# A change to a kernel

A Trainium2 kernel in raw Bass. Each change is traced through the code before it is run; then its result is given, and at the end why.

## The inputs

From the reference program:

~~~python
D_MODEL = 1024
BATCH = 1
SEQ = 512
DEPTH = 1
DEC_BATCH = 8
DEC_SEQ = 4
PAST_LEN = 4096
PAGE_SIZE = 128
N_META = 16
EPS = 1e-6
GDN_HEADS = 8
GDN_DK = 64
GDN_DV = 64
CONV_W = 4
GDN_CHUNK = 64
MLA_HEADS = 8
MLA_D_NOPE = 64
MLA_D_ROPE = 32
MLA_D_V = 64
Q_LORA = 384
KV_LORA = 256
ROPE_THETA = 10000.0
Q_BLOCK = 128
D_FF = 4 * D_MODEL
GDN_QK_W = GDN_HEADS * GDN_DK
GDN_V_W = GDN_HEADS * GDN_DV
CONV_CH = 2 * GDN_QK_W + GDN_V_W
MLA_V_W = MLA_HEADS * MLA_D_V
MIX_WIDTH = GDN_V_W + MLA_V_W
IN_SIZES = (CONV_CH, GDN_V_W, GDN_HEADS, GDN_HEADS, Q_LORA, KV_LORA, MLA_D_ROPE)
IN_COLS = CONV_CH + GDN_V_W + 2 * GDN_HEADS + Q_LORA + KV_LORA + MLA_D_ROPE
MLA_SCALE = (MLA_D_NOPE + MLA_D_ROPE) ** -0.5
kernel_name = 'hymba_gdn_mla_step'
_drawn_inputs = setup_inputs
def setup_inputs(seed: int = 0) -> dict:
    key = jax.random.key(seed)
    ks = jax.random.split(key, 24)
    f32 = jnp.float32
    n_pages = PAST_LEN // PAGE_SIZE
    n_used = DEC_BATCH * n_pages
    n_pool = (5 * n_used) // 4
    def nrm(k, shape, scale):
        return jax.random.normal(k, shape, f32) * scale
    def gain(k, shape):
        return 1.0 + 0.1 * jax.random.normal(k, shape, f32)
    page_table = jax.random.permutation(ks[6], n_pool)[:n_used].reshape(DEC_BATCH, n_pages).astype(jnp.int32)
    dt = jnp.exp(jax.random.uniform(ks[10], (DEPTH, GDN_HEADS), f32, math.log(1e-3), math.log(1e-1)))
    dt_bias = dt + jnp.log(-jnp.expm1(-dt))
    a_log = jnp.log(jax.random.uniform(ks[9], (DEPTH, GDN_HEADS), f32, 1.0, 16.0))
    return {
        'x_prompt': nrm(ks[0], (BATCH, SEQ, D_MODEL), 1.0),
        'x_sample': nrm(ks[1], (DEC_BATCH, DEC_SEQ, D_MODEL), 1.0),
        'cache_latent': nrm(ks[2], (DEPTH, n_pool, PAGE_SIZE, KV_LORA), 1.0),
        'cache_krope': nrm(ks[3], (DEPTH, n_pool, PAGE_SIZE, MLA_D_ROPE), 1.0),
        'state_conv': nrm(ks[4], (DEPTH, DEC_BATCH, CONV_W - 1, CONV_CH), 1.0),
        'state_ssm': nrm(ks[5], (DEPTH, DEC_BATCH, GDN_HEADS, GDN_DK, GDN_DV), GDN_DK ** -0.5),
        'page_table': page_table,
        'meta_tokens': nrm(ks[7], (N_META, D_MODEL), 1.0),
        'norm_mix_g': gain(ks[8], (DEPTH, D_MODEL)),
        'w_in': nrm(ks[11], (DEPTH, D_MODEL, IN_COLS), D_MODEL ** -0.5),
        'conv_w': nrm(ks[12], (DEPTH, CONV_W, CONV_CH), CONV_W ** -0.5),
        'a_log': a_log,
        'dt_bias': dt_bias,
        'gdn_norm_g': gain(ks[13], (DEPTH, GDN_DV)),
        'q_norm_g': gain(ks[14], (DEPTH, Q_LORA)),
        'w_q_b': nrm(ks[15], (DEPTH, Q_LORA, MLA_HEADS, MLA_D_NOPE + MLA_D_ROPE), Q_LORA ** -0.5),
        'kv_norm_g': gain(ks[16], (DEPTH, KV_LORA)),
        'w_kv_b': nrm(ks[17], (DEPTH, KV_LORA, MLA_HEADS, MLA_D_NOPE + MLA_D_V), KV_LORA ** -0.5),
        'w_out': nrm(ks[18], (DEPTH, MIX_WIDTH, D_MODEL), MIX_WIDTH ** -0.5),
        'norm_mlp_g': gain(ks[19], (DEPTH, D_MODEL)),
        'w_up': nrm(ks[20], (DEPTH, D_MODEL, D_FF), D_MODEL ** -0.5),
        'w_down': nrm(ks[21], (DEPTH, D_FF, D_MODEL), D_FF ** -0.5),
        'final_norm_g': gain(ks[22], (D_MODEL,)),
    }
def setup_inputs(seed=0):
    import zlib
    import numpy as np
    out = dict(_drawn_inputs(seed))
    spreads = {}
    factors = {'cache_latent': 3.067, 'cache_krope': 5.683, 'q_norm_g': 5.974}
    for name, (base, spread) in spreads.items():
        noise = np.random.default_rng([zlib.crc32(name.encode()), seed]).standard_normal(out[name].shape)
        drawn = base * np.exp(spread * noise) if base else spread * noise
        out[name] = jnp.asarray(drawn.astype(out[name].dtype))
    for name, factor in factors.items():
        out[name] = (out[name] * factor).astype(out[name].dtype)
    return out
~~~

## The kernel

This version passes the check below. Parts that the changes do not touch are left out, as marked.

~~~python
from contextlib import ExitStack
import numpy as np
import concourse.bass as bass
from concourse import mybir
F32 = mybir.dt.float32
F32R = mybir.dt.float32r
I32 = mybir.dt.int32
ALU = mybir.AluOpType
ACT = mybir.ActivationFunctionType
AX_ = mybir.AxisListType.X
P = 128
DM = 1024
DT = DM // P
NP = 528
BS, TS = 8, 4
NS = BS * TS
T = NP + NS
META = 16
# ... lines 19 to 21 left out
H = 8
DK = 64
CH = 16
NU = T // CH
NUP = NP // CH
PAIRS = H // 2
EPS = 1e-6
DN, DR = 64, 32
KV = 256
# ... lines 31 to 33 left out
NPAGE = 32
SCALE = float(DN + DR) ** -0.5
WC = 256
# ... lines 37 to 39 left out
def shape_constants():
# ... lines 41 to 80 left out
    rows = {k: np.ascontiguousarray(v.reshape(H, -1), dtype=np.float32) for k, v in r.items()}
    return big, rows
def blob(parts):
    at, where = 0, {}
# ... lines 85 to 90 left out
VEC = {}
# ... lines 92 to 95 left out
def build(nc, big_at, row_at, a):
# ... lines 97 to 101 left out
    DVE_STEP = steps_in_order("norms_inverted a_abs gates beta_negated rl_diff decay_diff or_sum or_normed "
                              "ql_copied q_padded")
    limit = nc.sbuf_usable_end
    def put(name, shape, dt, at):
        size = int(np.prod(shape[1:])) * 4
        assert at + size <= limit, (name, at + size, limit)
        return nc.alloc_sbuf_tensor_at(name, shape, dt, offset=at), at + (size + 31 & ~31)
    at = nc.sbuf_base + 31 & ~31
    nbig = sum(n for _, n in big_at.values())
    nrow = sum(n for _, n in row_at.values())
    HT, at = put("HT", [P, DT, T], F32, at)
    x_at = at
    XH, at = put("XH", [P, DT, T], F32R, at)
    XL, at = put("XL", [P, DT, T], F32R, at)
# ... lines 116 to 122 left out
    WH[1], at = put("WH1", [P, DT, WC], F32R, at)
    WL[0], at = put("WL0", [P, DT, WC], F32R, at)
    WL[1], at = put("WL1", [P, DT, WC], F32R, at)
    CST, at = put("CST", [P, nbig], F32, at)
# ... lines 127 to 135 stand in the diff
    KQT, r1 = put("KQT", [P, 8, T], F32, r0)
    MIXT, _ = put("MIXT", [P, DT, T], F32, r0)
    XS = [put(f"XS{i}", [P, DM], F32, r0 + i * DM * 4)[0] for i in range(2)]
    GM, at = put("GM", [P, DM], F32, r0 + 2 * DM * 4)
    XR, _ = put("XR", [P, 2, 5], F32, at)
    VBD, r2 = put("VBD", [P, PAIRS, NU, 2, CH], F32, r1)
    XN, _ = put("XN", [P, 5, DM], F32, r2)
    ZG, r3 = put("ZG", [P, PAIRS, T], F32, r2)
    LATT, at = put("LATT", [P, 2, T], F32, r3)
    KROPE, at = put("KROPE", [P, T], F32, at)
    spec_at = at
    SPEC, at = put("SPEC", [P, T], F32, at)
    CQ, at = put("CQ", [P, 3, T], F32, at)
    TAIL, r4 = put("TAIL", [P, 12, 48], F32, at)
    XP, CV = [None, None], [None, None]
    XPW = 3 + NP + BS * 7
# ... lines 152 to 155 left out
    CSN, at = put("CSN", [BS * 3, 12 * P], F32, at)
    CST3, conv_end = put("CST3", [P, 12, BS * 3], F32, at)
    CONVO, _ = put("CONVO", [48, 12 * P], F32, raw_at)
    LNAT, _ = put("LNAT", [P, 5, KV + DR], F32, raw_at + DT * WC * 4)
    at = r4
    AX, ATX, P1, TI, KDX, VB = [], [], [], [], [], []
    for i in range(2):
        for name, held, shape in (("AX", AX, [P, 2, P]), ("ATX", ATX, [P, P]), ("P1_", P1, [P, P]),
                                  ("TI", TI, [P, P]), ("KDX", KDX, [P, P]), ("VB", VB, [P, DK])):
            t, at = put(f"{name}{i}", shape, F32, at)
            held.append(t)
    AB2, at = put("AB2", [P, 2, P], F32, at)
    AB4, at = put("AB4", [P, 2, P], F32, at)
    B8, at = put("B8", [P, P], F32, at)
    P2, at = put("P2", [P, P], F32, at)
    P4, at = put("P4", [P, P], F32, at)
    YB, at = put("YB", [P, DK], F32, at)
    VNX, at = put("VNX", [P, PAIRS, DK], F32, at)
    VNC, at = put("VNC", [P, DK], F32, at)
    OS, at = put("OS", [P, DK], F32, at)
    SD, at = put("SD", [P, PAIRS, DK], F32, at)
    ST, at = put("ST", [P, PAIRS, DK], F32, at)
    gdn_end = at
    ROWS, at = put("ROWS", [H, nrow], F32, r4)
    SCR, at = put("SCR", [H, T], F32, at)
    BROW, at = put("BROW", [H, 3, T], F32, at)
    assert at >= conv_end
    RNR, at = put("RNR", [H, 2, T], F32, at)
    RL, at = put("RL", [P, 7, NU], F32, at)
    EGL, at = put("EGL", [P, PAIRS, NU], F32, at)
    EGLS, at = put("EGLS", [P, PAIRS, BS], F32, at)
    KBD, _ = put("KBD", [P, PAIRS, NU, 2, CH], F32, x_at)
    QBD, _ = put("QBD", [P, PAIRS, NU, 2, CH], F32, x_at + DT * T * 4)
    GW, _ = put("GW", [P, 2, NU, CH], F32, tmp_at)
    SS, at = put("SS", [P, PAIRS, BS, DK], F32, w_at)
    OR, at = put("OR", [P, NU + 1, DK], F32, at)
    W1, at = put("W1", [P, 4, DK], F32, at)
    W2, at = put("W2", [P, 4, PAIRS, DK], F32, at)
    RED, at = put("RED", [P, DK], F32, at)
    AB1C, at = put("AB1C", [P, 3, NU, CH], F32, at)
    assert at <= w_at + 4 * DT * WC * 4
    ORQ, _ = put("ORQ", [P, NU, DK], F32, x_at + DT * T * 4)
    QT, _ = put("QT", [96, H, T], F32, x_at)
    KT, _ = put("KT", [96, H, T], F32, x_at + DT * T * 4)
    VN, at = put("VN", [P, 5, H * 64], F32, r1)
    QRT, at = put("QRT", [P, T], F32, at)
    PR, PT = [None, None], [None, None]
    PR[0], at = put("PR0", [P, NP], F32, at)
    PR[1], at = put("PR1", [P, NP], F32, at)
    assert at <= r2
    PT[0], at = put("PT0", [P, 5, P], F32, r2)
    PT[1], at = put("PT1", [P, 5, P], F32, at)
# ... lines 208 to 222 stand in the diff
    SME, at = put("SME", [P, 2, 4], F32, at)
    ML, at = put("ML", [P, 2, 4], F32, at)
    WVB, at = put("WVB", [P, 2, H * 64], F32, max(at, gdn_end))
# ... lines 226 to 246 stand in the diff
    AR = [None, None]
    AR[0], at = put("AR0", [P, T], F32, at)
    AR[1], at = put("AR1", [P, T], F32, at)
    YO, _ = put("YO", [P, 5, DM], F32, r1)
    GF, at = put("GF", [P, DM], F32, r0)
    YR, at = put("YR", [P, 2, 5], F32, at)
    YTILES = [(META + P * i, P) for i in range(4)] + [(NP, NS)]
    N_STORES = 5 * 2 + 2 + 1 + BS + 2 + PAIRS
# ... lines 255 to 258 left out
    with ctx:
        made = {}
        def sem(name):
            if name not in made:
                made[name] = ctx.enter_context(nc.semaphore(name))
            return made[name]
        def ps(name, shape, dt=F32):
            return ctx.enter_context(nc.psum_tensor(name, shape, dt))
        PS = ps("PS", [P, 8, 512])
# ... lines 268 to 270 left out
        def vecs(name, k=0, rows=P):
            o, _ = VEC[name]
            return VECS[0:rows, o + k:o + k + 1]
        class Chain:
            def __init__(self, eng, name):
                self.eng, self.sem, self.n = eng, sem(name), 0
            def __call__(self, ins):
                self.n += 1
                ins.then_inc(self.sem, 1)
                self.eng.wait_ge(self.sem, self.n)
# ... lines 281 to 294 stand in the diff
        headmask = cst("headmask")
        block = ctx.enter_context(nc.Block())
        @block.sync
        def _(sp):
            sp.dma_start(ident, a["big"][:, 0:P]).then_inc(sem("ident_in"), 16)
            for i in range(5):
                n = min(P, T - P * i)
                sp.dma_start(XN[0:n, i, :], a["hin"][P * i:P * i + n, :]).then_inc(sem(f"x_in{i}"), 16)
                if i == 0:
                    sp.dma_start(GM[:, :], a["gmix"]).then_inc(sem("gm_in"), 16)
            sp.dma_start(VECS[:, :], a["vec"]).then_inc(sem("vec_in"), 16)
            def load_weights(w):
                if w >= 2:
                    sp.wait_ge(sem("w_split"), w - 1)
                sp.dma_start(RAW[w % 2][:, :, :], a["w_stream"][w]).then_inc(sem(f"w_in{w % 2}"), 16)
            load_weights(0)
            sp.dma_start(CST[:, P:], a["big"][:, P:]).then_inc(sem("cst_in"), 16)
            sp.dma_start(CSN[:, :], a["cstate"]).then_inc(sem("cstate_in"), 16)
            for w in range(1, N_IN):
                load_weights(w)
                if w == 8:
                    sp.wait_ge(sem("silu_done"), 12)
                    sp.dma_start(ROWS[:, :], a["rows"]).then_inc(sem("rows_in"), 16)
            sp.wait_ge(sem("tile_done"), 22)
            sp.wait_ge(sem("lat_done"), 2)
            sp.dma_start(PG[:, :], a["pages"].broadcast_to([P, BS * NPAGE])).then_inc(sem("pages_in"), 16)
            sp.dma_start(SS[:, :, :, :], a["sstate"]).then_inc(sem("ss_in"), 16)
            out = [0]
            def store(dst, src):
                sp.dma_start(dst, src).then_inc(sem("stored"), 16)
                out[0] += 16
            sp.wait_ge(sem("lat_rows"), 5)
            for i in range(5):
                n = min(P, NP - P * i)
                store(a["lat_p"][P * i:P * i + n, :], LNAT[0:n, i, 0:KV])
                store(a["kr_p"][P * i:P * i + n, :], LNAT[0:n, i, KV:KV + DR])
            store(a["lat_s"], LNAT[16:48, 4, 0:KV])
            store(a["kr_s"], LNAT[16:48, 4, KV:KV + DR])
            sp.wait_ge(sem("conv_rows"), 3)
            store(a["conv_p"], CONVO[13:16, :])
            for b in range(BS):
                store(a["conv_s"][b], CONVO[16 + 4 * b + 1:16 + 4 * b + 4, :])
            sp.wait_ge(sem("stored"), out[0])
            sp.dma_start(WQ[:, :, :, :], a["wq"]).then_inc(sem("wq_in"), 16)
            sp.dma_start(WKB[:, :, :], a["wkb"]).then_inc(sem("wkb_in"), 16)
            sp.wait_ge(sem("compact"), 3)
            sp.dma_start(WVB[:, :, :], a["wvb"]).then_inc(sem("wvb_in"), 16)
            sp.wait_ge(sem("st_done"), NUP + 1)
            for par in range(2):
                rows = slice(64 * par, 64 * par + 64)
                store(a["ssm_p"][:, par].rearrange("p k v -> k p v"), ST[rows, :, :])
            sp.wait_ge(sem("ss_done"), 2)
            for p in range(PAIRS):
                store(a["ssm_s"][:, p].rearrange("b q k v -> (q k) b v"), SS[:, p, :, :])
            assert out[0] == 16 * N_STORES
# ... lines 350 to 359 stand in the diff
                    sp.wait_ge(sem("res_added"), DT)
                    sp.dma_start(GF[:, :], a["gfin"]).then_inc(sem("gf_in"), 16)
            for i, (_, n) in enumerate(YTILES):
                sp.wait_ge(sem("y_rows"), i + 1)
                sp.dma_start(a["y_p"][P * i:P * i + P, :] if i < 4 else a["y_s"], YO[0:n, i, :])                    .then_inc(sem("y_stored"), 16)
            sp.wait_ge(sem("y_stored"), 16 * len(YTILES))
            sp.wait_ge(sem("stored"), out[0])
        @block.tensor
        def _(pe):
            def token_transposes(i, src, banks, signal):
                n = min(P, T - P * i)
                for g in range(2):
                    for d in range(4):
                        last = pe.transpose(PS[:, banks[g], P * d:P * d + n],
                                            src[0:n, P * (4 * g + d):P * (4 * g + d + 1)], ident[0:n, 0:n])
# ... lines 375 to 402 left out
            def spread_norm(i):
                pe.wait_ge(sem("rows_in"), 16)
                pe.wait_ge(sem("dve_step"), DVE_STEP["norms_inverted"])
# ... lines 406 to 411 left out
            def gates_to_columns():
                pe.wait_ge(sem("rows_in"), 16)
                pe.wait_ge(sem("dve_step"), DVE_STEP["gates"])
# ... lines 415 to 487 left out
                    pe.wait_ge(sem("dve_step"), DVE_STEP["beta_negated"])
# ... lines 489 to 545 left out
            def kv(u):
                if u >= 1:
                    pe.wait_ge(sem("kv_copied"), u)
                for p in range(PAIRS):
                    rows = slice(32 * p, 32 * p + 32)
# ... lines 551 to 625 left out
            for h in range(H):
                if h == 3:
                    pe.wait_ge(sem("dve_step"), DVE_STEP["or_normed"])
# ... lines 629 to 653 left out
            def new_scores(g):
                if g == 0:
                    pe.wait_ge(sem("dve_step"), DVE_STEP["q_padded"])
# ... lines 657 to 662 left out
                pe.matmul(PS[:, 7, 0:NS], QRF[:, g, :], KRN4[:, :], start=False, stop=True).then_inc(sem("new_sc"), 1)
            def new_transposes(g):
                pe.wait_ge(sem("new_exp"), g + 1)
                pe.transpose(PS[0:NS, 5, 0:P], PE_[0][:, 0:NS], ident).then_inc(sem("new_pt"), 1)
            def new_values(g):
# ... lines 668 to 670 left out
                pe.matmul(PS[:, 6, 0:KV], PTE[0][0:NS, 0, :], CNEW[:, :], start=True, stop=True)                  .then_inc(sem("new_pv"), 1)
# ... lines 672 to 683 left out
            pe.wait_ge(sem("dve_step"), DVE_STEP["ql_copied"])
# ... lines 685 to 708 left out
            def transposes(n):
# ... lines 710 to 718 left out
                pe.transpose(PS[0:META, 7, 0:nq], p[0:nq, 0:META], ident[0:nq, 0:nq]).then_inc(sem("pt_mm"), 1)
# ... lines 720 to 737 left out
            for n in range(len(STEPS) + 1):
                if n < len(STEPS):
                    transposes(n)
                if n + 3 < len(STEPS):
                    scores(n + 3)
# ... lines 743 to 803 stand in the diff
                    for c in range(2):
                        last = pe.transpose(PS[:, 5, P * (2 * c + g):P * (2 * c + g) + P], ACC[:, g, P * c:P * c + P],
                                            ident)
                last.then_inc(sem("pe_step"), 1)
                pe.wait_ge(sem("act_step"), ACT_STEP["ol_copied"])
                for h in range(H):
                    for c in range(2):
                        rhs = OLT[:, c, :, :].rearrange("p g (b h t) -> p g b h t", b=4, h=H)[:, :, :, h, :]
# ... lines 812 to 857 left out
        def _(act):
# ... lines 859 to 869 left out
            def weights_high(w):
# ... lines 871 to 873 left out
                act.activation(WH[w % 2][:, :, :], RAW[w % 2][:, :, :], ACT.Copy).then_inc(sem("w_high"), 1)
# ... lines 875 to 881 left out
            for i in range(6):
                if i < 5:
# ... lines 884 to 890 left out
                    act.activation(XR[0:n, 0, i:i + 1], XR[0:n, 0, i:i + 1], ACT.Sqrt, scale=1.0 / DM,
                                   bias=EPST[0:n, 0:1]).then_inc(sem("x_root"), 1)
                for k in (2 * i - 2, 2 * i - 1):
                    if k >= 0:
                        act.wait_ge(sem("xt_done"), k + 1)
                        act.activation(four_tiles(k, XH), transposed(k % 4, k // 2), ACT.Copy).then_inc(sem("high"), 1)
# ... lines 897 to 899 left out
            act.activation(CST3[:, :, :], PS[:, 6, 0:288].rearrange("p (m k) -> p m k", m=12),
                           ACT.Copy).then_inc(sem("act_step"), 1)
            act.wait_ge(sem("act_step"), ACT_STEP["cstate_copied"])
            def silu_out(m):
# ... lines 904 to 906 left out
                else:
                    if m == 8:
                        act.wait_ge(sem("vbd_zero"), 1)
                    for par in range(2):
                        rows = slice(64 * par, 64 * par + 64)
# ... lines 912 to 931 left out
                act.wait_ge(sem("dve_step"), DVE_STEP["a_abs"])
# ... lines 933 to 993 left out
            act.activation(RL[:, 0:3, :], PS[:, 0, 0:3 * NU].rearrange("p (x u) -> p x u", x=3),
                           ACT.Copy).then_inc(sem("act_step"), 1)
            act.wait_ge(sem("dve_step"), DVE_STEP["rl_diff"])
            link(act.activation(RL[:, 3, :], RL[:, 1, :], ACT.Exp))
            act.activation(RL[:, 5, :], RL[:, 5, :], ACT.Exp).then_inc(sem("act_step"), 1)
            act.wait_ge(sem("pe_step"), PE_STEP["egl_mm"])
            act.activation(EGL[:, :, :], PS[:, 1, 0:PAIRS * NU].rearrange("p (x u) -> p x u", x=PAIRS), ACT.Exp)
            act.activation(EGLS[:, :, :], PS[:, 1, 256:256 + PAIRS * BS].rearrange("p (x u) -> p x u", x=PAIRS),
                           ACT.Exp).then_inc(sem("act_step"), 1)
# ... lines 1003 to 1009 left out
            act.wait_ge(sem("dve_step"), DVE_STEP["decay_diff"])
            act.activation(GW[:, :, :, :], GW[:, :, :, :], ACT.Exp, scale=-1.0).then_inc(sem("act_step"), 1)
            for i in range(5):
                n = min(P, T - P * i)
                act.wait_ge(sem("lat_t"), i + 1)
                act.activation(LNAT[0:n, i, :], PS[0:n, 4 + i % 2, 0:KV + DR], ACT.Copy).then_inc(sem("lat_rows"), 1)
            for g in range(3):
                act.wait_ge(sem("conv_t"), g + 1)
                act.activation(CONVO[:, 512 * g:512 * g + 512], PS[0:48, 1 + g, :], ACT.Copy).then_inc(sem("conv_rows"), 1)
            def copy_ab2(u):
# ... lines 1020 to 1022 left out
                act.activation(AB2[:, :, :], PS[:, 0, 0:2 * P].rearrange("p (x n) -> p x n", x=2),
                               ACT.Copy).then_inc(sem("ab2_copied"), 1)
            def copy_ab4(u):
# ... lines 1026 to 1028 left out
                act.activation(AB4[:, :, :], PS[:, 2, 0:2 * P].rearrange("p (x n) -> p x n", x=2),
                               ACT.Copy).then_inc(sem("ab4_copied"), 1)
            def copy_b8(u):
# ... lines 1032 to 1034 left out
                act.activation(B8[:, :], PS[:, 2, 0:P], ACT.Copy).then_inc(sem("b8_copied"), 1)
            def copy_kv(u):
# ... lines 1037 to 1040 left out
                act.activation(VB[u % 2][:, :], PS[:, 3, P:P + DK], ACT.Copy,
                               scale=RL[:, 0, u:u + 1]).then_inc(sem("kv_copied"), 1)
            def scale_qs(u):
                act.wait_ge(sem("qs_mm"), u + 1)
                act.activation(OS[:, :], PS[:, 7, 0:DK], ACT.Copy, scale=RL[:, 3, u:u + 1]).then_inc(sem("os_done"), 1)
# ... lines 1046 to 1058 left out
            act.wait_ge(sem("dve_step"), DVE_STEP["or_sum"])
            act.activation(RL[:, 0, :], RL[:, 0, :], ACT.Sqrt, scale=1.0 / DK, bias=EPSC).then_inc(sem("act_step"), 1)
# ... lines 1061 to 1065 left out
            for h in range(H):
                if h == 4:
                    act.wait_ge(sem("gdn_out"), 5)
                    act.wait_ge(sem("pe_step"), PE_STEP["cnew_t"])
                    act.activation(CNEW[:, :], PS[0:NS, 2, 0:KV], ACT.Copy).then_inc(sem("act_step"), 1)
# ... lines 1071 to 1076 left out
                act.activation(KT[DN:DN + DR, h, :], KROPE[0:DR, :], ACT.Copy).then_inc(sem("k_copied"), 1)
# ... lines 1078 to 1081 left out
            def new_copy(g):
                act.wait_ge(sem("new_pt"), g + 1)
                act.activation(PTE[0][0:NS, 0, :], PS[0:NS, 5, 0:P], ACT.Copy).then_inc(sem("new_ptc"), 1)
            for i, (k0, n) in enumerate(KBLOCKS):
                act.wait_ge(sem("v_nat"), i + 1)
                act.activation(VN[0:n, i, :], PS[0:n, i % 4, :], ACT.Copy).then_inc(sem("v_copied"), 1)
# ... lines 1088 to 1093 left out
            def exps(n):
# ... lines 1095 to 1100 left out
                src = PS[:, 2 * (n % 3):2 * (n % 3) + 2, :].rearrange("p b n -> p (b n)")
                act.activation(PR[n % 2][0:nq, 0:META + P * i], src[0:nq, 512 - META:512 + P * i], ACT.Exp,
                               bias=sx[:, 1:2], scale=SCALE, accum_out=sx[:, 2:3]).then_inc(sem("exp_done"), 1)
            def copy_pt(n):
# ... lines 1105 to 1109 left out
                if i:
                    act.activation(PT[n % 2][:, 0:i, 0:nq],
                                   PS[:, 6, 0:P * i].rearrange("p (k q) -> p k q", q=P)[:, :, 0:nq], ACT.Copy)
                act.activation(PT[n % 2][0:META, 4, 0:nq], PS[0:META, 7, 0:nq], ACT.Copy).then_inc(sem("pt_copied"), 1)
            exps(0)
            exps(1)
            for n in range(len(STEPS)):
# ... lines 1117 to 1146 stand in the diff
            weights_high(N_IN)
            act.wait_ge(sem("pe_step"), PE_STEP["ol_t"])
            act.activation(OLT[:, :, :, :], PS[:, 5, :].rearrange("p (c g q) -> p c g q", c=2, g=2),
                           ACT.Copy).then_inc(sem("act_step"), 1)
            act.wait_ge(sem("pe_step"), PE_STEP["os_mm"])
            act.activation(MIXT[:, PAIRS:DT, NP:T], PS[:, 6, 0:4 * NS].rearrange("p (x t) -> p x t", x=PAIRS),
                           ACT.Copy).then_inc(sem("act_step"), 1)
            act.wait_ge(sem("act_step"), ACT_STEP["os_copied"])
            for d in range(PAIRS, DT):
                act.activation(XH[:, d, META:], MIXT[:, d, META:], ACT.Copy).then_inc(sem("high"), 1)
            for w in (1, 2):
                weights_high(N_IN + w)
            for d in range(DT):
                act.wait_ge(sem("res_added"), d + 1)
                act.activation(NH[:, d, META:], HT[:, d, META:], ACT.Copy, scale=vecs("g_mlp", d)).then_inc(sem("high"), 1)
# ... lines 1162 to 1166 left out
            def a_high(g, j):
# ... lines 1168 to 1170 left out
                act.activation(AH[:, j, META:], AR[j % 2][:, META:], ACT.Copy).then_inc(sem("a_high"), 1)
# ... lines 1172 to 1181 left out
            for i, (_, n) in enumerate(YTILES):
# ... lines 1183 to 1189 left out
                act.activation(YR[0:n, 0, i:i + 1], YR[0:n, 0, i:i + 1], ACT.Sqrt, scale=1.0 / DM,
                               bias=EPST[0:n, 0:1]).then_inc(sem("y_root"), 1)
        @block.vector
        def _(dve):
# ... lines 1194 to 1202 left out
            def invert(name):
                dve.wait_ge(sem("root"), ROOT[name])
                cols = slice(META if name == "mlp" else 0, T)
                dve.reciprocal(RSTD[:, cols], RSTD[:, cols]).then_inc(sem("rstd"), 1)
                dve.wait_ge(sem("rstd"), ROOT[name])
            def invert_norms():
                dve.wait_ge(sem("act_step"), ACT_STEP["rn_root"])
                link(dve.reciprocal(RNR[:, :, :], RNR[:, :, :]))
                dve.tensor_scalar(RNR[:, 0, :], RNR[:, 0, :], DK ** -0.5, None, ALU.mult).then_inc(sem("dve_step"), 1)
# ... lines 1212 to 1235 left out
            def gates_abs():
                dve.wait_ge(sem("act_step"), ACT_STEP["a_biased"])
                link(dve.tensor_scalar(BROW[:, 2, :], SCR[:, :], -1.0, None, ALU.mult))
                dve.tensor_tensor(BROW[:, 2, :], BROW[:, 2, :], SCR[:, :], ALU.max).then_inc(sem("dve_step"), 1)
            def gates_sums():
# ... lines 1241 to 1252 left out
                last.then_inc(sem("dve_step"), 1)
                dve.tensor_scalar(SCR[:, :], BROW[:, 0, :], -1.0, None, ALU.mult).then_inc(sem("dve_step"), 1)
# ... lines 1255 to 1313 left out
            dve.tensor_tensor(RL[:, 5, :], RL[:, 2, :], RL[:, 1, :], ALU.subtract).then_inc(sem("dve_step"), 1)
# ... lines 1315 to 1330 left out
            dve.tensor_scalar(GW[:, 0, :, :], GW[:, 0, :, :], 0.0, None, ALU.max).then_inc(sem("dve_step"), 1)
# ... lines 1332 to 1343 left out
            for j in range(4):
                rows = slice(32 * j, 32 * j + 32)
# ... lines 1346 to 1460 left out
            dve.tensor_reduce(RL[:, 0, :], ORQ[:, :, :], AX_, ALU.add).then_inc(sem("dve_step"), 1)
# ... lines 1462 to 1464 left out
            dve.tensor_tensor(OR[:, 0:NU, :], OR[:, 0:NU, :], RL[:, 0, :].unsqueeze(2).broadcast_to([P, NU, DK]),
                              ALU.mult).then_inc(sem("dve_step"), 1)
            rope = cst("rope")
            def gate_outputs(b):
# ... lines 1469 to 1471 left out
                for u2 in range(2):
                    nq = 4 if b < 4 else 2 - u2
                    for par in range(2):
                        src, dst = slice(64 * u2, 64 * u2 + 64), slice(64 * par, 64 * par + 64)
                        o = PS[src, O_BANKS[b], :].rearrange("p (q x y t) -> p x q y t", q=4, x=PAIRS,
                                                             y=2)[:, :, 0:nq, par, :]
                        cols = [t[dst, 0:PAIRS, P * b:].rearrange("p x (u t) -> p x u t", t=CH)
# ... lines 1479 to 1481 left out
            for h in range(H):
# ... lines 1483 to 1485 left out
                for (c, n), b in zip(LATE, (2 * (h % 2), 2 * (h % 2) + 1)):
                    dve.tensor_tensor(QT[DN:DN + DR, h, c:c + n], PS[64:96, b, 0:n], rope[64:96, c:c + n], ALU.mult)
                    last = dve.tensor_tensor(QRT[64:96, c:c + n], PS[96:128, b, 0:n], rope[96:128, c:c + n], ALU.mult)
                link(last)
                dve.tensor_tensor(QT[DN:DN + DR, h, META:], QT[DN:DN + DR, h, META:], QRT[64:96, META:],
# ... lines 1491 to 1495 left out
            for c in range(2):
                src = PS[:, 1, 256 * c:256 * c + 256].rearrange("p (h g b t) -> p g b h t", h=H, g=2, b=4)
                for g in range(2):
                    for b in range(4):
                        last = dve.tensor_copy(QF[:, g, c, 32 * b:32 * b + 32].rearrange("p (h t) -> p h t", h=H),
                                               src[:, g, b])
            last.then_inc(sem("dve_step"), 1)
# ... lines 1503 to 1509 stand in the diff
                dve.wait_ge(sem("new_sc"), g + 1)
                o, _ = big_at["newmask"]
                link(dve.tensor_tensor(PS[:, 7, 0:NS], PS[:, 7, 0:NS], CST[:, o + NS * g:o + NS * g + NS], ALU.add))
                link(dve.tensor_reduce(ML[:, g, 0:1], PS[:, 7, 0:NS], AX_, ALU.max))
                dve.tensor_scalar(ML[:, g, 3:4], ML[:, g, 0:1], -SCALE, None, ALU.mult).then_inc(sem("new_max"), 1)
                dve.wait_ge(sem("new_pv"), g + 1)
                dve.tensor_copy(ACC[:, g, :], PS[:, 6, 0:KV]).then_inc(sem("new_acc"), 1)
            causal = cst("causal")
            def maxima(n):
# ... lines 1519 to 1523 left out
                src = PS[:, 2 * (n % 3):2 * (n % 3) + 2, :].rearrange("p b n -> p (b n)")
                c = 512 - META if i == 0 else 512 + P * (i - 1)
                diagonal = src[0:nq, c:c + nq]
                link(dve.tensor_tensor(diagonal, diagonal, causal[0:nq, 0:nq], ALU.add))
                sx = SMX[0:nq, n % 3, :]
                link(dve.tensor_reduce(sx[:, 0:1], src[0:nq, 512 - META:512 + P * i], AX_, ALU.max))
                dve.tensor_scalar(sx[:, 1:2], sx[:, 0:1], -SCALE, None, ALU.mult).then_inc(sem("pmax_done"), 1)
# ... lines 1531 to 1538 left out
            def prompt_out(n):
# ... lines 1540 to 1542 left out
                rows = slice(64 * (h % 2), 64 * (h % 2) + 64)
                dve.tensor_copy(MIXT[rows, PAIRS + h // 2, q0:q0 + nq], PS[64:128, 7, 0:nq]).then_inc(sem("po_copied"), 1)
# ... lines 1545 to 1547 left out
            for n in range(len(STEPS)):
                if n + 1 < len(STEPS):
                    scale_p(n + 1)
                if n + 3 < len(STEPS):
                    maxima(n + 3)
# ... lines 1553 to 1566 stand in the diff
                dve.tensor_scalar(s[:, 1:2], s[:, 1:2], -SCALE, None, ALU.mult).then_inc(sem("ce_max"), 1)
            def accumulate(n):
# ... lines 1569 to 1585 stand in the diff
                                  ALU.mult).then_inc(sem("acc_scaled"), 1)
            for d in range(DT):
                dve.wait_ge(sem("high"), HALF0["out"] + d + 1)
                low(XL[:, d, META:], MIXT[:, d, META:], XH[:, d, META:]).then_inc(sem("split"), 1)
                if d == PAIRS - 1:
# ... lines 1591 to 1644 left out
        def _(pool):
# ... lines 1646 to 1656 left out
            def own_parts(u):
# ... lines 1658 to 1664 left out
                pool.tensor_tensor(P1[u % 2][:, :], AX[u % 2][:, 0, :], ident, ALU.add).then_inc(sem("p1_done"), 1)
# ... lines 1666 to 1677 left out
            pool.memset(QRF[:, :, :], 0.0).then_inc(sem("q_zeroed"), 1)
            def gather(n):
                for b in range(4):
                    pool.indirect_dma_start(CN[n % 4][b][:, :, :].rearrange("p r d -> p (r d)"), None, KEYS,
                                            bass.IndirectOffsetOnAxis(IDX[:, 4 * n + b:4 * n + b + 1], 0))\
                        .then_inc(sem(f"cn_in{n % 4}_{b}"), 16)
            pool.wait_ge(sem("idx_done"), 1)
            pool.wait_ge(sem("o_t"), 5)
            pool.wait_ge(sem("stored"), 16 * N_STORES)
            gather(0)
            pool.wait_ge(sem("pe_step"), PE_STEP["ql_mm"])
            gather(1)
# ... lines 1690 to 1705 stand in the diff
    def chunks(w):
        return w.reshape(DT, P, -1, WC).transpose(2, 1, 0, 3)
    def columns(v):
        return v.reshape(-1, P).T
    w = w_in[0]
    q_at = 2048 + 2 * H
    r_at = q_at + QL + KV
    zero = np.zeros((DM, 24), w.dtype)
    special = [w[:, r_at:r_at + DR], w[:, r_at + 16:r_at + DR], w[:, r_at:r_at + 16], w[:, 2048:2056], zero,
# ... lines 1715 to 1720 left out
    wq = np.concatenate([wq, wq[..., DN + 16:], wq[..., DN:DN + 16]], -1)
# ... lines 1722 to 1745 left out
def kernel(**inputs):
# ... lines 1747 to 1749 left out
    big, rows = shape_constants()
# ... lines 1751 to 1760 left out
~~~

## The check

Each version is built for the chip and then run in the instruction-level simulator with its race detector on. The run must end, and the outputs must be finite and agree with the reference within bounds. A version can fail by a data race, a semaphore race, a deadlock, NaN or inf, wrong values, a read of memory that it has not written, or a refusal by the build. The simulator fills memory that was never written with NaN and refuses most reads of bytes that still belong to an earlier tile.

## Change 1, to the kernel above

~~~diff
--- before.py
+++ after.py
@@ -127,9 +127,10 @@
     VECS, at = put("VECS", [P, NVEC], F32, at)
     tmp_at = at
     TMP, at = put("TMP", [P, 2, T], F32, at)
-    PG, idx_at = put("PG", [P, BS * NPAGE], I32, at)
-    IDX, _ = put("IDX", [P, BS * NPAGE // 4], I32, idx_at)
+    PG, _ = put("PG", [P, BS * NPAGE], I32, at)
     RSTD, at = put("RSTD", [P, T], F32, at)
+    IDX, _ = put("IDX", [P, BS * NPAGE // 4], I32, at - BS * NPAGE)
+    QXR, _ = put("QXR", [P, 2, P], F32, at - BS * NPAGE - 2 * P * 4)
     EPST, at = put("EPST", [P, 1], F32, at)
     EPSC = EPST[:, 0:1]
     r0 = at
@@ -208,15 +209,14 @@
     SMX, at = put("SMX", [P, 3, 4], F32, at)
     KRN4, at = put("KRN4", [P, NS], F32, at)
     CNEW, at = put("CNEW", [NS, KV], F32, at)
-    OLT, at = put("OLT", [P, 2, 2, P], F32, at)
     assert at <= r3
     WQ, at = put("WQ", [P, 3, H, P], F32, raw_at)
     WKB, at = put("WKB", [P, 2, H * DN], F32, at)
     assert at <= w_at
-    KRN, PE_, PTE = [], [], []
+    PE_, PTE = [], []
     at = r4
     for i in range(2):
-        for name, held, shape in (("KRN", KRN, [P, 4, 4, DR]), ("PE", PE_, [P, 512]), ("PTE", PTE, [P, 4, P])):
+        for name, held, shape in (("PE", PE_, [P, 512]), ("PTE", PTE, [P, 4, P])):
             t, at = put(f"{name}{i}", shape, F32, at)
             held.append(t)
     ACC, at = put("ACC", [P, 2, KV], F32, at)
@@ -226,21 +226,19 @@
     wvb_end = at
     QF, at = put("QF", [P, 2, 2, P], F32, spec_at)
     QRF, at = put("QRF", [P, 2, P], F32, at)
+    QX, at = put("QX", [P, 2, 8, P], F32, at)
     assert at <= r4
     rows_of = 4 * (KV + DR) * 4
     cn_at = [[x + rows_of * b for b in range(4)] for x in (w_at, w_at + 4 * rows_of, x_at + 4 * rows_of, r1)]
     cn_at[1][3] = wvb_end
     CN = [[put(f"CN{i}_{b}", [P, 4, KV + DR], F32, cn_at[i][b])[0] for b in range(4)] for i in range(4)]
     assert cn_at[1][2] + rows_of <= w_at + 4 * DT * WC * 4
-    CT, at = [None] * 9, x_at
-    for i in range(9):
-        CT[i], at = put(f"CT{i}", [P, 512], F32, at)
-    assert at <= x_at + 4 * 4 * (KV + DR) * 4
+    xt_at = [[x_at + rows_of * b for b in range(4)], [tmp_at, r1 + 4 * rows_of, r3, wvb_end + rows_of]]
+    XT = [[put(f"XT{i}_{b}", [P, 4, KV + DR], F32, xt_at[i][b])[0] for b in range(4)] for i in range(2)]
+    OLT, at = put("OLT", [P, 2, 2, P], F32, r3 + rows_of)
+    assert at <= spec_at
     WKBT, at = put("WKBT", [DN, H, KV], F32, w_at + 4 * 4 * (KV + DR) * 4)
     assert at <= w_at + 4 * DT * WC * 4
-    CT_BANKS = (0, 1, 2, 7)
-    CT_DVE = {0: 1, 2: 2, 4: 3, 6: 4}
-    CT_ACT = {1: 1, 3: 2, 5: 3, 7: 4, 8: 5}
     NH, at = put("NH", [P, DT, T], F32R, r1)
     NL, at = put("NL", [P, DT, T], F32R, at)
     AH, AL = XH, XL
@@ -281,14 +279,6 @@
         SQ0 = {"qk": 0, "cq": 8, "ckv": 11, "mlp": 13}
         ROOT = {"cq": 1, "ckv": 2, "mlp": 3}
         HALF0 = {"out": 10, "mlp": 18}
-        def wait_copied(eng, n, u):
-            if u in CT_DVE:
-                eng.wait_ge(sem("ct_dve"), 4 * n + CT_DVE[u])
-            else:
-                eng.wait_ge(sem("ct_act"), 5 * n + CT_ACT[u])
-        def wait_scored(eng, n, u):
-            if n >= 0:
-                eng.wait_ge(sem("ct_used"), 3 * n + (1 if u < 4 else 2 if u < 8 else 3))
         def norm_banks(i):
             return (4, 5) if i == 0 or i % 2 else (6, 7)
         ident, ones = cst("ident"), cst("ones")
@@ -350,10 +340,18 @@
             sp.wait_ge(sem("o_t"), 5)
             sp.wait_ge(sem("stored"), out[0])
             sp.dma_start(WKBT[:, :, :], a["wkbt"]).then_inc(sem("wkbt_in"), 16)
+            sp.wait_ge(sem("dve_step"), DVE_STEP["q_padded"])
+            for i in range(4):
+                for l in range(4):
+                    for g in range(2):
+                        sp.dma_start(QX[32 * i:32 * i + 32, g, l::4, :], QF[32 * l:32 * l + 32, g, :, :])\
+                            .then_inc(sem("qx_in"), 16)
+                if i:
+                    sp.dma_start(QXR[32 * i:32 * i + 32, :, :], QXR[0:32, :, :]).then_inc(sem("qx_in"), 16)
             sp.wait_ge(sem("k_mm"), H)
             load_weights(N_IN)
             sp.wait_ge(sem("ce_pv"), 15)
-            sp.wait_ge(sem("ct_used"), 16 * 3)
+            sp.wait_ge(sem("xs_done"), 16)
             for w in range(N_IN + 1, NW):
                 load_weights(w)
                 if w == N_IN + N_OUT + 3:
@@ -743,61 +741,44 @@
                 if n >= 1:
                     prompt_values(n - 1)
             pe.wait_ge(sem("po_copied"), len(STEPS))
-            def cache_transposes(n, u):
-                x = 9 * n + u
-                if x >= 4:
-                    wait_copied(pe, (x - 4) // 9, (x - 4) % 9)
-                if u == 8:
-                    pe.wait_ge(sem("kr_packed"), n + 1)
-                elif u < 4:
-                    pe.wait_ge(sem(f"cn_in{n % 4}_{u}"), 16 * (n // 4 + 1))
-                for j in range(4):
-                    src = CN[n % 4][u % 4][:, j, P * (u // 4):P * (u // 4) + P] if u < 8 else KRN[n % 2][:, j, :, :]
-                    last = pe.transpose(PS[:, CT_BANKS[x % 4], P * j:P * j + P], src, ident)
-                last.then_inc(sem("ct_mm"), 1)
-            def cache_scores(n, c):
-                if c == 0 and n >= 2:
-                    pe.wait_ge(sem("ce_exp"), n - 1)
-                g, bank = n // 8, 3 + n % 2
-                for b in range(4):
-                    wait_copied(pe, n, 4 * c + b)
-                for b in range(4):
-                    last = pe.matmul(PS[32 * b:32 * b + 32, bank, :], QF[:, g, c, 32 * b:32 * b + 32], CT[4 * c + b][:, :],
-                                     start=(c == 0), stop=False)
-                last.then_inc(sem("ct_used"), 1)
-            def cache_rope_scores(n):
-                wait_copied(pe, n, 8)
-                pe.matmul(PS[:, 3 + n % 2, :], QRF[:, n // 8, :], CT[8][:, :], start=False,
-                          stop=True).then_inc(sem("ct_used"), 1)
+            def cache_scores(n):
+                if n == 0:
+                    pe.wait_ge(sem("qx_in"), 16 * 35)
+                else:
+                    pe.wait_ge(sem("ce_exp"), n)
+                pe.wait_ge(sem("xt_made"), 4 * n + 4)
+                g = n // 8
+                for m in range(9):
+                    for r in range(4):
+                        rows = slice(32 * r, 32 * r + 32)
+                        for b in range(4):
+                            cols = slice(32 * b, 32 * b + 32)
+                            q = QX[rows, g, m, cols] if m < 8 else QXR[rows, g, cols]
+                            last = pe.matmul(PS[cols, r, 0:P], q, XT[n % 2][b][rows, :, 32 * m:32 * m + 32],
+                                             start=(m == 0), stop=(m == 8))
+                last.then_inc(sem("xs_done"), 1)
             def cache_p(n):
                 pe.wait_ge(sem("ce_exp"), n + 1)
-                if n >= 1:
-                    pe.wait_ge(sem("ce_ptc"), n)
+                if n >= 2:
+                    pe.wait_ge(sem("ce_ptc"), n - 1)
                 for j in range(4):
-                    last = pe.transpose(PS[:, 5, P * j:P * j + P], PE_[n % 2][:, P * j:P * j + P], ident)
+                    last = pe.transpose(PS[:, 4 + n % 2, P * j:P * j + P], PE_[n % 2][:, P * j:P * j + P], ident)
                 last.then_inc(sem("ce_pt"), 1)
             def cache_values(n):
                 pe.wait_ge(sem("ce_ptc"), n + 1)
-                if n >= 1:
-                    pe.wait_ge(sem("acc_done"), n)
+                if n >= 2:
+                    pe.wait_ge(sem("acc_done"), n - 1)
                 for j in range(4):
                     for b in range(4):
-                        last = pe.matmul(PS[32 * b:32 * b + 32, 6, 0:KV], PTE[n % 2][:, j, 32 * b:32 * b + 32],
+                        last = pe.matmul(PS[32 * b:32 * b + 32, 6 + n % 2, 0:KV], PTE[n % 2][:, j, 32 * b:32 * b + 32],
                                          CN[n % 4][b][:, j, 0:KV], start=(j == 0), stop=(j == 3))
                 last.then_inc(sem("ce_pv"), 1)
             for n in range(17):
-                for u in range(9):
-                    if n < 16:
-                        cache_transposes(n, u)
-                    if n >= 1 and u == 1:
-                        cache_scores(n - 1, 1)
-                        cache_rope_scores(n - 1)
-                    if n < 16 and u == 5:
-                        cache_scores(n, 0)
-                    if n >= 1 and u == 6:
-                        cache_p(n - 1)
-                    if n >= 1 and u == 8:
-                        cache_values(n - 1)
+                if n < 16:
+                    cache_scores(n)
+                if n >= 1:
+                    cache_p(n - 1)
+                    cache_values(n - 1)
             def sample_outputs():
                 for g in range(2):
                     pe.wait_ge(sem("acc_scaled"), g + 1)
@@ -1117,30 +1098,26 @@
                 copy_pt(n)
                 if n + 2 < len(STEPS):
                     exps(n + 2)
-            def cache_copy(n, u):
-                act.wait_ge(sem("ct_mm"), 9 * n + u + 1)
-                wait_scored(act, n - 1, u)
-                act.activation(CT[u][:, :], PS[:, CT_BANKS[(9 * n + u) % 4], :], ACT.Copy).then_inc(sem("ct_act"), 1)
             def cache_exp(n):
                 act.wait_ge(sem("ce_max"), n + 1)
                 if n >= 2:
                     act.wait_ge(sem("ce_pt"), n - 1)
                 s = SME[:, n % 2, :]
                 act.activation(s[:, 3:4], s[:, 0:1], ACT.Exp, scale=SCALE)
-                act.activation(PE_[n % 2][:, :], PS[:, 3 + n % 2, :], ACT.Exp, bias=s[:, 1:2], scale=SCALE,
+                src = PS[:, 0:4, 0:P].rearrange("p a (j k) -> p j a k", j=4)
+                act.activation(PE_[n % 2][:, :].rearrange("p (j a k) -> p j a k", j=4, a=4), src, ACT.Exp,
+                               bias=s[:, 1:2], scale=SCALE,
                                accum_out=s[:, 2:3]).then_inc(sem("ce_exp"), 1)
             for n in range(17):
-                for u in range(9):
-                    if n < 16 and u in CT_ACT:
-                        cache_copy(n, u)
-                    if n >= 1 and u == 4:
-                        cache_exp(n - 1)
-                    if n >= 1 and u == 7:
-                        act.wait_ge(sem("ce_pt"), n)
-                        if n >= 3:
-                            act.wait_ge(sem("ce_pv"), n - 2)
-                        act.activation(PTE[(n - 1) % 2][:, :, :], PS[:, 5, :].rearrange("p (j q) -> p j q", j=4),
-                                       ACT.Copy).then_inc(sem("ce_ptc"), 1)
+                if n >= 1:
+                    act.wait_ge(sem("ce_pt"), n)
+                    if n >= 3:
+                        act.wait_ge(sem("ce_pv"), n - 2)
+                    act.activation(PTE[(n - 1) % 2][:, :, :],
+                                   PS[:, 4 + (n - 1) % 2, :].rearrange("p (j q) -> p j q", j=4),
+                                   ACT.Copy).then_inc(sem("ce_ptc"), 1)
+                if n < 16:
+                    cache_exp(n)
             for d in range(PAIRS):
                 act.activation(XH[:, d, META:], MIXT[:, d, META:], ACT.Copy).then_inc(sem("high"), 1)
             act.wait_ge(sem("ce_pv"), 16)
@@ -1503,7 +1480,9 @@
             for g in range(2):
                 for b in range(4):
                     c0 = NP + 16 * g + 4 * b
-                    last = dve.tensor_copy(QRF[32 * b:32 * b + 32, g, 32 * b:32 * b + 32].rearrange(
+                    dve.tensor_copy(QRF[32 * b:32 * b + 32, g, 32 * b:32 * b + 32].rearrange(
+                        "p (h t) -> p h t", h=H), QT[DN:DN + DR, :, c0:c0 + TS])
+                    last = dve.tensor_copy(QXR[0:32, g, 32 * b:32 * b + 32].rearrange(
                         "p (h t) -> p h t", h=H), QT[DN:DN + DR, :, c0:c0 + TS])
             last.then_inc(sem("dve_step"), 1)
             for g in range(2):
@@ -1553,14 +1532,16 @@
                 if n >= 1:
                     prompt_out(n - 1)
             prompt_out(len(STEPS) - 1)
-            def cache_copy(n, u):
-                dve.wait_ge(sem("ct_mm"), 9 * n + u + 1)
-                wait_scored(dve, n - 1, u)
-                dve.tensor_copy(CT[u][:, :], PS[:, CT_BANKS[(9 * n + u) % 4], :]).then_inc(sem("ct_dve"), 1)
+            def cache_turn(n, b):
+                dve.wait_ge(sem(f"cn_in{n % 4}_{b}"), 16 * (n // 4 + 1))
+                if n >= 2:
+                    dve.wait_ge(sem("xs_done"), n - 1)
+                dve.transpose(XT[n % 2][b][:, :, :].rearrange("p j d -> p (j d)"),
+                              CN[n % 4][b][:, :, :].rearrange("p j d -> p (j d)")).then_inc(sem("xt_made"), 1)
             def cache_max(n):
                 g, s = n // 8, SME[:, n % 2, :]
-                dve.wait_ge(sem("ct_used"), 3 * n + 3)
-                link(dve.tensor_reduce(s[:, 1:2], PS[:, 3 + n % 2, :], AX_, ALU.max))
+                dve.wait_ge(sem("xs_done"), n + 1)
+                link(dve.tensor_reduce(s[:, 1:2], PS[:, 0:4, 0:P], mybir.AxisListType.XY, ALU.max))
                 link(dve.tensor_tensor(s[:, 1:2], s[:, 1:2], ML[:, g, 0:1], ALU.max))
                 link(dve.tensor_tensor(s[:, 0:1], ML[:, g, 0:1], s[:, 1:2], ALU.subtract))
                 link(dve.tensor_copy(ML[:, g, 0:1], s[:, 1:2]))
@@ -1569,17 +1550,17 @@
                 g, s = n // 8, SME[:, n % 2, :]
                 dve.wait_ge(sem("ce_pv"), n + 1)
                 link(dve.scalar_tensor_tensor(ML[:, g, 1:2], ML[:, g, 1:2], s[:, 3:4], s[:, 2:3], ALU.mult, ALU.add))
-                dve.scalar_tensor_tensor(ACC[:, g, :], ACC[:, g, :], s[:, 3:4], PS[:, 6, 0:KV], ALU.mult,
+                dve.scalar_tensor_tensor(ACC[:, g, :], ACC[:, g, :], s[:, 3:4], PS[:, 6 + n % 2, 0:KV], ALU.mult,
                                          ALU.add).then_inc(sem("acc_done"), 1)
                 dve.wait_ge(sem("acc_done"), n + 1)
-            for n in range(17):
-                for u in range(9):
-                    if n < 16 and u in CT_DVE:
-                        cache_copy(n, u)
-                    if n >= 1 and u == 3:
+            for n in range(18):
+                for b in range(4):
+                    if n < 16:
+                        cache_turn(n, b)
+                    if 1 <= n < 17 and b == 2:
                         cache_max(n - 1)
-                    if n >= 1 and u == 8:
-                        accumulate(n - 1)
+                    if n >= 2 and b == 1:
+                        accumulate(n - 2)
             for g in range(2):
                 link(dve.reciprocal(ML[:, g, 2:3], ML[:, g, 1:2]))
                 dve.tensor_scalar(ACC[:, g, :], ACC[:, g, :], ML[:, g, 2:3], None,
@@ -1690,16 +1671,9 @@
             pool.wait_ge(sem("pv_done"), len(STEPS))
             gather(2)
             gather(3)
-            for n in range(16):
-                if n >= 2:
-                    pool.wait_ge(sem("ct_mm"), 9 * (n - 1))
-                for b in range(4):
-                    pool.wait_ge(sem(f"cn_in{n % 4}_{b}"), 16 * (n // 4 + 1))
-                    last = pool.tensor_copy(KRN[n % 2][:, :, b, :], CN[n % 4][b][:, :, KV:KV + DR])
-                last.then_inc(sem("kr_packed"), 1)
-                if 1 <= n < 13:
-                    pool.wait_ge(sem("ce_pv"), n)
-                    gather(n + 3)
+            for n in range(1, 13):
+                pool.wait_ge(sem("ce_pv"), n)
+                gather(n + 3)
 def laid_out(x_prompt, x_sample, cache_latent, cache_krope, state_conv, state_ssm, page_table, meta_tokens,
              norm_mix_g, w_in, conv_w, a_log, dt_bias, gdn_norm_g, q_norm_g, w_q_b, kv_norm_g, w_kv_b, w_out,
              norm_mlp_g, w_up, w_down, final_norm_g):
~~~

### Trace

1. The diff, hunk by hunk.
- IDX moves to the last 256 bytes of RSTD; QXR (1024 bytes) is new just before it; PG stays at RSTD's start.
- OLT leaves the r2 area; KRN is dropped, so PE_, PTE, ACC, SME, ML and WVB move down.
- QX is new after QRF; XT[2][4] replaces CT; OLT goes to `r3 + rows_of`.
- The `ct_*` helpers go. Sync gains 35 DMAs on `qx_in` and waits for `xs_done` 16.
- PE: scores go to banks 0-3 by row tile, P transposes to banks 4/5, values to 6/7.
- ACT: `cache_exp` reads four banks; the PTE copy alternates banks.
- DVE: copies QXR, turns CN with `dve.transpose`, reduces over XY, accumulates one trip later.
- Pool: no packing; gathers only.

2. RSTD area. RSTD is 2240 bytes: PG at 0..1024, QXR at 960..1984, IDX at 1984..2240. Does QXR destroy PG? Only PG's last 64 bytes, with QXR written at q_padded. The PG-to-IDX arithmetic is in left-out lines, so its order against that copy is not visible; the printed lines show no fault. XT1_0 covers `tmp_at`..+4608, that is TMP (4480) and 128 bytes of PG. It misses QXR and IDX. RSTD's next printed use is "mlp", downstream of `acc_scaled`.

3. Other placements. `rows_of` = 4608.
- QX: QF 2048 + QRF 1024 + QX 8192 = 11264. From `spec_at` to `r4`: SPEC 2240 + CQ 6720 + TAIL 2304 = 11264. The assert holds exactly.
- XT[0]: `x_at`..+18432, abutting CN[2].
- XT1_1: r1+18432..23040, that is r2+512..5120. PT0 and PT1 end at r2+5120, so SMX, KRN4 and CNEW are untouched.
- XT1_2: r3..+4608, over LATT and 128 bytes of KROPE. OLT then ends at r3+6656, below `spec_at` = r3+6720.
- PE_/PTE/ACC/SME/ML take 10304 bytes from r4, and gdn_end is r4+14080. WVB therefore spans 14080..18176, CN1_3 ends at 22784 and XT1_3 at r4+27392.

The limit and CST's size are not printed, so the total cannot be formed.

4. Are the old tenants finished? DVE reaches `cache_turn(0, 0)` only after `prompt_out(len(STEPS) - 1)`, which follows the last prompt values. QT, KT, PT, VN and LATT reads on PE precede those values. XT[1] is first written a trip later. QX is written by Sync after q_padded; CQ's consumers fed QT before it, and TAIL's reader chain was awaited with `conv_rows` 3. ACC no longer overlaps ST, which was being stored. WVB starts 320 bytes lower, at gdn_end, hence clear of the GDN tiles from AX to ST.

5. Does QX hold the right rows? `QX[32 * i:..., g, l::4, :]` selects m = l and l+4, shape [32, 2, 128]. The source `QF[32 * l:..., g, :, :]` is [32, 2, 128] over c. So m = 4c+l, and latent row 128c+32l+d equals 32m+d. All four quadrants get it. QXR is filled on partitions 0..31 for both g and all 128 columns, and copied to three more quadrants. DMAs: 4·4·2 + 3 = 35, and PE waits `16 * 35`, the full total; no partial count is used. The last DVE copy carries the q_padded increment, after the QRF copies in that FIFO.

6. The turn. The Trainium skill states that a DVE transpose works as independent 32×32 blocks, SBUF to SBUF. Columns 288j+32m..+32 are one block, since 288 = 9·32. Then XT[32r+d, j, 32m+k] = CN[32r+k, j, 32m+d]. The moving operand `XT[...][rows, :, 32 * m:32 * m + 32]` is [32, 4, 32], so N = 128; K = 32 with both operands at 32r, output at 32b. m = 8 is columns 256..287, the rope part. Output bank r holds j·32+k. ACT's `"p a (j k) -> p j a k"` writes 128j+32a+k, the partition order that `cache_values` needs.

7. PSUM groups. Could row tiles collide? Row tile r writes only bank r, and column tiles b occupy separate quadrants. Each bank×quadrant has one `start=(m == 0)` followed by eight accumulations. No open group shares a zero region with another.

8. First trips. DVE trip 0: four turns, `xt_made` 4. PE `cache_scores(0)` gives `xs_done` 1. DVE trip 1: turns 0-2, `cache_max(0)` gives `ce_max` 1, then turn 3 brings `xt_made` to 8. ACT trip 0: `cache_exp(0)`, `ce_exp` 1. PE trip 1: scores(1), `xs_done` 2; `cache_p(0)`, `ce_pt` 1; values(0) wait for `ce_ptc` 1, which ACT trip 1 supplies before it waits for `ce_max` 2. DVE trip 2: turns 0 and 1 (`xs_done` 1 met), `accumulate(0)` on `ce_pv` 1, then max(1) on `xs_done` 2. No cycle.

9. Middle trip, n = 8. scores(8) waits `ce_exp` 8 and `xt_made` 36. turn(8) waits `xs_done` 7, which is scores(6), the last reader of XT[0]. values(8) in bank 6 wait `acc_done` 7, which is accumulate(6), the last reader of bank 6. cache_p(8) in bank 4 waits `ce_ptc` 7, copy 6. PTE and PE_ reuse is held by `ce_pv` and `ce_pt`.

Can SME be overwritten too soon, now that accumulation lags? accumulate(n) runs in DVE trip n+2; cache_max(n+2) runs in trip n+3, and exp(n+2) waits for it. ACT's exp(n) reads precede cache_max(n+2), because scores(n+2) waits `ce_exp` n+2. ML's running sums still go in order of n.

10. Gathers. `gather(n + 3)` after `ce_pv` n rewrites slot (n−1)%4. values(n−1) have finished, and its turn finished before scores(n−1). Trip 12 issues gather(15). PE has lost its own `cn_in` wait, but `xt_made` follows DVE's wait on it for the same tile. Each `cn_in` value is awaited before the next gather into that slot.

11. Last trips. DVE trip 16 does accumulate(14) and max(15), trip 17 accumulate(15). ACT then writes XH d 0..3 over XT[0]: its `ce_pt` 16 comes after scores(15) on PE, hence after scores(14). XL is written after accumulate(15). Sync's `xs_done` 16 replaces `ct_used` 48. Banks 5 and 6 in `sample_outputs` follow `acc_scaled`.

12. Legality. DVE and ACT may read several PSUM banks at once, and GpSimd touches no PSUM. `l::4` slices and an XY reduction are the least familiar forms; the printed lines do not contradict them. The Trainium skill does not say whether a DVE transpose takes fp32, but gives no limit on it.

13. Weighing. No fault was found in ordering, indices or coverage. The riskiest new access is `cache_turn` rewriting XT[n % 2], closed by `dve.wait_ge(sem("xs_done"), n - 1)`. What remains is the unsummed SBUF limit for XT1_3 and the build's view of the new operand forms. The forecast is a pass.

Verdict before the run: it passes the check (chance of passing: 77 in 100).

### Result

The version passed the check. It also gave the right result on a Trainium2 chip.

## Why change 1 passed

A near version failed with a data race:

~~~text
PsumBankConflict: PSUM bank conflict (core 0): PE WRITE(PS) and the earlier Activation READ(PS) both use PSUM bank 0, partitions 0-31, and nothing orders them: the earlier instruction is Activation instruction #549 and engine PE is only synchronized with Activation instructions through #547.
Prior Instruction I-11727 : ACT Activation out=[dt.float32@PE0_141_set:[[512, 128], [1, 512]], dt.float32@SME_146_set+2:[[8, 128], [1, 1]]] in=[dt.float32@PS_set:[[4096, 128], [32, 4], [512, 4], [1, 32]], dt.float32@SME_146_set+1:[[8, 128], [1, 1]], 0.10206207261596575, 0] func=ActivationFunctionType.Exp  update:S[ce_exp]++1
[cut]
~~~

From that version to this one:

~~~diff
--- before.py
+++ after.py
@@ -745,8 +745,8 @@
                 if n == 0:
                     pe.wait_ge(sem("qx_in"), 16 * 35)
-                if n >= 2:
-                    pe.wait_ge(sem("ce_exp"), n - 1)
+                else:
+                    pe.wait_ge(sem("ce_exp"), n)
                 pe.wait_ge(sem("xt_made"), 4 * n + 4)
-                g, c = n // 8, P * (n % 2)
+                g = n // 8
                 for m in range(9):
                     for r in range(4):
@@ -755,5 +755,5 @@
                             cols = slice(32 * b, 32 * b + 32)
                             q = QX[rows, g, m, cols] if m < 8 else QXR[rows, g, cols]
-                            last = pe.matmul(PS[cols, r, c:c + P], q, XT[n % 2][b][rows, :, 32 * m:32 * m + 32],
+                            last = pe.matmul(PS[cols, r, 0:P], q, XT[n % 2][b][rows, :, 32 * m:32 * m + 32],
                                              start=(m == 0), stop=(m == 8))
                 last.then_inc(sem("xs_done"), 1)
@@ -1105,5 +1105,5 @@
                 s = SME[:, n % 2, :]
                 act.activation(s[:, 3:4], s[:, 0:1], ACT.Exp, scale=SCALE)
-                src = PS[:, 0:4, P * (n % 2):P * (n % 2) + P].rearrange("p a (j k) -> p j a k", j=4)
+                src = PS[:, 0:4, 0:P].rearrange("p a (j k) -> p j a k", j=4)
                 act.activation(PE_[n % 2][:, :].rearrange("p (j a k) -> p j a k", j=4, a=4), src, ACT.Exp,
                                bias=s[:, 1:2], scale=SCALE,
@@ -1542,5 +1542,5 @@
                 g, s = n // 8, SME[:, n % 2, :]
                 dve.wait_ge(sem("xs_done"), n + 1)
-                link(dve.tensor_reduce(s[:, 1:2], PS[:, 0:4, P * (n % 2):P * (n % 2) + P], mybir.AxisListType.XY, ALU.max))
+                link(dve.tensor_reduce(s[:, 1:2], PS[:, 0:4, 0:P], mybir.AxisListType.XY, ALU.max))
                 link(dve.tensor_tensor(s[:, 1:2], s[:, 1:2], ML[:, g, 0:1], ALU.max))
                 link(dve.tensor_tensor(s[:, 0:1], ML[:, g, 0:1], s[:, 1:2], ALU.subtract))
~~~

Banks 0-3 serve every step of the cache scores. PE writes them in `PS[cols, r, 0:P]`; DVE reads them for the maximum and ACT for the exponent. With a single set of columns, scores(n) must not start before exp(n-1) has finished reading.

`pe.wait_ge(sem("ce_exp"), n)` ensures that. Each `cache_exp` increments `ce_exp` once, on the activation that reads PS, so the value n means that exp(0) to exp(n-1) are done. DVE's maximum is covered too, because `cache_exp` first waits for `ce_max`.

The near version gave odd and even steps different columns, `c:c + P`, and waited only for `ce_exp` n - 1, with no such wait for n = 1. Its columns were disjoint but its banks were not. The message names a PE write and Activation #549, both in bank 0, partitions 0-31, with PE synchronized only through #547. The printed operands (`PE0`, `SME` +2, PS offset 0) show an even step; exp(0) against scores(1) is likely, since the message does not give the step.

The deciding rule is on the PSUM skill page and in the message: accesses by two engines are kept apart by bank and quadrant, not by column. The page reports a hardware collision for disjoint columns as well; the near version on a chip is not run.

The trace in hindsight. The forecast was right. Step 9 holds the decisive fact, "scores(8) waits `ce_exp` 8", but does not tie it to ACT's read of banks 0-3. Step 8 lists scores(1) without its wait for `ce_exp` 1. Step 13 names XT reuse as the riskiest access, not these banks. Steps 7 and 9 check row tiles and banks 4 and 6.



Step 2 on PG against IDX, step 3 on the SBUF total and step 4 on old tenants rest partly on left-out lines. The result settles the space and build doubts of steps 3 and 12, the fp32 DVE transpose and the XY reduction included; the chip run also gave right values.

To carry over. When a PSUM score tile that PE rewrites is read by another engine in the previous step, check that the wait covers every reader of that bank and quadrant; alternating columns inside one bank does not double-buffer it.
